# A change to a kernel

A Trainium2 kernel in raw Bass. Each change is traced through the code before it is run; then its result is given, and at the end why.

## The inputs

From the reference program:

~~~python
D_MODEL = 1024
BATCH = 1
SEQ = 128
DEPTH = 2
DEC_BATCH = 1
DEC_SEQ = 512
PAST_LEN = 128
GRID_W = 64
N_AB_LAYERS = (DEPTH + 1) // 2
N_CD_LAYERS = DEPTH // 2
MIX_WIDTH = D_MODEL
HEAD_DIM = 64
ROPE_THETA = 10000.0
RMS_EPS = 1e-6
Q_BLOCK = 128
CONV_W = 4
CONV_LEFT = 2
CONV_RIGHT = CONV_W - 1 - CONV_LEFT
LRU_WIDTH = MIX_WIDTH // 2
LRU_BLOCKS = 8
LRU_BW = LRU_WIDTH // LRU_BLOCKS
LRU_C = 8.0
DIFF_HEADS = (MIX_WIDTH // 2) // (2 * HEAD_DIM)
DIFF_QK = DIFF_HEADS * 2 * HEAD_DIM
DIFF_V = DIFF_HEADS * 2 * HEAD_DIM
IN_AB = 2 * LRU_WIDTH + 2 * DIFF_QK + DIFF_V
DELTA_HEADS = 4
DELTA_DK = (MIX_WIDTH // 2) // DELTA_HEADS
DELTA_DV = DELTA_DK
DELTA_WIDTH = DELTA_HEADS * DELTA_DV
DELTA_CONV_CH = 2 * DELTA_HEADS * DELTA_DK + DELTA_WIDTH
DELTA_CHUNK = 64
GQA_HEADS = (MIX_WIDTH // 2) // HEAD_DIM
GQA_KV_HEADS = 2
GQA_GROUP = GQA_HEADS // GQA_KV_HEADS
GQA_WIDTH = GQA_HEADS * HEAD_DIM
N_EXPERTS = 16
EC_CAPACITY_FACTOR = 2
EXPERT_FF = D_MODEL // 2
~~~

The reference program's inputs, by name, type and shape:

~~~text
x_prompt: float32 [1, 128, 1024]
x_sample: float32 [1, 512, 1024]
state_lru: float32 [1, 1, 2, 512]
cache_diff_k: float32 [1, 1, 128, 4, 2, 64]
cache_diff_v: float32 [1, 1, 128, 4, 128]
state_delta: float32 [1, 1, 2, 4, 128, 128]
cache_gqa_k: float32 [1, 1, 128, 2, 64]
cache_gqa_v: float32 [1, 1, 128, 2, 64]
c: float32 [1, 1024]
c_ctx: float32 [1024]
norm1_g: float32 [2, 1024]
norm2_g: float32 [2, 1024]
w_mod: float32 [2, 1024, 6144]
b_mod: float32 [2, 6144]
w_in_ab: float32 [1, 1024, 2560]
lru_conv_w: float32 [1, 4, 512]
lru_conv_b: float32 [1, 512]
lru_wa: float32 [1, 2, 8, 64, 64]
lru_ba: float32 [1, 2, 512]
lru_wi: float32 [1, 2, 8, 64, 64]
lru_bi: float32 [1, 2, 512]
lru_lam: float32 [1, 2, 512]
diff_q_gain: float32 [1, 64]
diff_k_gain: float32 [1, 64]
diff_lam: float32 [1, 4, 64]
diff_sub_gain: float32 [1, 128]
w_in_cd: float32 [1, 1024, 2832]
delta_conv_w: float32 [1, 4, 1536]
delta_a_log: float32 [1, 2, 4]
delta_dt_bias: float32 [1, 2, 4]
delta_norm_g: float32 [1, 128]
gqa_q_gain: float32 [1, 64]
gqa_k_gain: float32 [1, 64]
w_out: float32 [2, 1024, 1024]
router_w: float32 [2, 1024, 16]
exp_w1: float32 [2, 16, 1024, 512]
exp_w3: float32 [2, 16, 1024, 512]
exp_w2: float32 [2, 16, 512, 1024]
~~~

## The kernel

This version passes the check below. Parts that the changes do not touch are left out, as marked.

~~~python
from contextlib import ExitStack
import concourse.bass as bass
from concourse import mybir
F32 = mybir.dt.float32
U32 = mybir.dt.uint32
ACT = mybir.ActivationFunctionType
ALU = mybir.AluOpType
AX_X = mybir.AxisListType.X
P = 128
D = 1024
KD = D // P
NS, NP = 512, 128
T = NS + NP
NT = T // P
ST = NS // P
# ... lines 16 to 30 left out
class Units:
    def __init__(self, n=4):
        self.uses = [0] * n
        self.of = {}
        self.next = 0
    def add(self, name, pair=None):
# ... lines 37 to 39 left out
        self.uses[pair] += 1
        self.of[name] = (pair, self.uses[pair])
# ... lines 42 to 49 left out
def build(nc, io, outs):
    with ExitStack() as ctx:
        def sb(name, shape, dt=F32):
            return ctx.enter_context(nc.sbuf_tensor(name, shape, dt))
        sems = {}
        def S(name):
            if name not in sems:
                sems[name] = ctx.enter_context(nc.semaphore("s_" + name))
            return sems[name]
        PSUM = ctx.enter_context(nc.psum_tensor("pairs", [P, 4, 1024], F32))
        pair_full = [S(f"pair_full{i}") for i in range(4)]
        pair_free = [S(f"pair_free{i}") for i in range(4)]
        units = Units()
# ... lines 63 to 98 left out
        rows = ar(0, NT, D)
# ... lines 100 to 116 left out
        sps = sm[:, 200:208]
# ... lines 118 to 122 left out
        def take(pe, name, pair=None):
            pair, n = units.add(name, pair)
            if n > 1:
                pe.wait_ge(pair_free[pair], n - 1)
            return PSUM[:, pair, :]
        def finish(ins, name):
            ins.then_inc(pair_full[units.of[name][0]], 1)
        def filled(eng, name):
            pair, n = units.of[name]
            eng.wait_ge(pair_full[pair], n)
            return PSUM[:, pair, :]
        def release(ins, name):
            ins.then_inc(pair_free[units.of[name][0]], 1)
        def emptied(eng, name):
            pair, n = units.of[name]
            eng.wait_ge(pair_free[pair], n)
# ... lines 139 to 141 left out
        bank_of = lambda b: PSUM[:, b // 2, 512 * (b % 2):512 * (b % 2) + 512]
        def b_take(pe, name, b):
# ... lines 144 to 146 left out
            return bank_of(b)
        def b_finish(ins, name):
            ins.then_inc(bank_full[banks.of[name][0]], 1)
        def b_filled(eng, name):
            b, n = banks.of[name]
            eng.wait_ge(bank_full[b], n)
            return bank_of(b)
# ... lines 154 to 209 left out
        def setup_dma(act):
# ... lines 211 to 215 left out
            for t in range(ST):
                act.dma_start(rows[:, t, :], io["x_sample"][0, t * P:t * P + P, :]).then_inc(q, 16)
            act.dma_start(rows[:, ST, :], io["x_prompt"][0]).then_inc(q, 16)
# ... lines 219 to 236 left out
        def setup_gates_dma(act):
            q = S("late_here")
            for r in range(2):
                for i, w in enumerate(("lru_wa", "lru_wi")):
                    for half in range(2):
                        src = io[w][0, r].rearrange("(t h) c d -> h c t d", h=2)[half]
                        act.dma_start(wg[64 * half:64 * half + 64, 2 * r + i, :, 64 * half:64 * half + 64],
                                      src).then_inc(q, 16)
        LATE_ALL = 16 * (19 + 8)
        def setup_pe(pe):
            pe.wait_ge(S("cols_here"), 16 * 3)
            ps = take(pe, "cols")
            pe.transpose(ps[:, 0:P], ar(6000, 128), ident)
            finish(pe.transpose(ps[:, 512:628], ar(6200, 128)[0:116, :], ident[0:116, 0:116]), "cols")
# ... lines 251 to 253 left out
        def keep_busy(pe, ps, n):
            for _ in range(n):
                pe.matmul(ps[:, 0:512], ident, cst[:, 0:4, :].rearrange("p a b -> p (a b)"), start=True, stop=True)
        def flip_in_pe(pe, tag):
            for k in range(KD):
                ps = take(pe, (tag, k))
                for t in range(NT):
                    last = pe.transpose(ps[:, t * P:t * P + P], rows[:, t, k * P:k * P + P], ident)
                finish(last, (tag, k))
# ... lines 263 to 269 left out
        def softplus_act(act, step, x, e):
            step(act.activation(e, x, ACT.Abs))
            return act.activation(e, e, ACT.Exp, scale=-1.0)
# ... lines 273 to 294 left out
        def setup_late_act(act, step):
# ... lines 296 to 298 left out
            act.activation(sps[:, 2:4], sps[:, 0:2], ACT.Exp).then_inc(S("lam_exp"), 1)
# ... lines 300 to 307 left out
        def setup_late_dve(v, step):
# ... lines 309 to 319 left out
            v.tensor_reduce(sps[:, 0:2], ar(6400, 2, 64), AX_X, ALU.add).then_inc(S("lam_dot"), 1)
            v.wait_ge(S("lam_exp"), 1)
            step(v.tensor_tensor(sps[:, 4:5], sps[:, 3:4], sps[:, 2:3], ALU.subtract))
            step(v.tensor_scalar(nlam, sps[:, 4:5], -LAM_INIT, None, ALU.add))
# ... lines 324 to 334 left out
        def mod_rows_pe(pe, i, pair=None):
# ... lines 336 to 340 left out
            ps = take(pe, u, pair)
# ... lines 342 to 346 left out
            finish(last, u)
            chunk_last[c] = u
        def mod_turn_pe(pe, i, pair=None):
            emptied(pe, ("mod_rows", i))
            u = ("mod", i)
            ps = take(pe, u, pair)
            for f in range(4):
                last = pe.transpose(ps[:, f * P:f * P + P], mrow[i % 2][:, f * P:f * P + P], ident)
            finish(last, u)
# ... lines 356 to 360 left out
        def late_mod_rows(pe, i, j):
# ... lines 362 to 365 left out
            w, ps = chunk(all_mods[i]), bank_of(7)
# ... lines 367 to 430 left out
        def norm_pe(pe, l, n):
            u = ("nrm", l, n)
            ps = take(pe, u)
            if n:
                keep_busy(pe, ps, 2)
            pe.wait_ge(S("sq_add"), ADDS[l, n] + KD - 1)
            pe.matmul(ps[:, 0:NS], ones, ssum[:, 0:NS], start=True, stop=True)
            finish(pe.matmul(ps[:, NS:T], ones, ssum[:, NS:T], start=True, stop=True), u)
# ... lines 439 to 479 left out
        def proj_T_pe(pe, l, c):
            w = arrived(pe, ("in", l, c, 0))
            for f in range(4):
                u = ("pT", l, c, f)
                ps = take(pe, u)
                lhs = lambda k: w[:, k, f * P:f * P + P]
                if l == 0 and c == 0 and f == 0:
# ... lines 487 to 490 left out
                    finish(last, u)
                    continue
                mmk(pe, ps[:, 0:NS], lhs, lambda k: hT[:, k, 0:NS])
                finish(mmk(pe, ps[:, NS:T], lhs, lambda k: hT[:, k, NS:T]), u)
            chunk_last["in", l, c, 0] = u
        def proj_R_pe(pe, l, c):
            w = arrived(pe, ("in", l, c, 0))
            n = chunk_src(("in", l, c, 0))[1]
            for tp in range(3):
                u = ("pR", l, c, tp)
                ps = take(pe, u)
                if l == 1 and c == 4 and tp == 0:
                    keep_busy(pe, ps, 6)
# ... lines 504 to 508 left out
                    finish(last, u)
# ... lines 510 to 513 left out
                finish(last, u)
# ... lines 515 to 548 left out
        def conv_dve(v, step, out, src, w, b):
# ... lines 550 to 553 left out
            for tap in range(1, 4):
                ins = v.scalar_tensor_tensor(out=out, in0=src[:, tap:tap + UW], scalar=w(tap), in1=out,
# ... lines 556 to 559 left out
        def lru_pe(pe):
            pe.wait_ge(S("late_here"), LATE_ALL)
            for ct in range(4):
                pe.wait_ge(S("u_ready"), ct + 1)
                for q in range(4):
                    u = ("gate", ct, q)
                    ps = take(pe, u)
                    pe.matmul(ps[:, 0:NS], wg[:, q, ct, :], uT[:, ct, 0:NS], start=True, stop=True)
                    finish(pe.matmul(ps[:, NS:UW], wg[:, q, ct, :], uT[:, ct, NS:UW], start=True, stop=True), u)
# ... lines 569 to 574 left out
        def lru_act(act, step):
            act.wait_ge(S("qk_rows"), 1)
            for i in range(9):
                if i < 8:
# ... lines 579 to 590 left out
                    step(act.activation(a, tr, ACT.Exp, scale=hs[:, c8:c8 + 1], bias=hs[:, c8:c8 + 1]))
# ... lines 592 to 610 left out
        def lru_dve(v, step):
            filled(v, ("pR", 0, 4, 2))
            v.wait_ge(S("u_ready"), 4)
            for i in range(9):
# ... lines 615 to 622 left out
                if i >= 1:
# ... lines 624 to 630 left out
                    r = slice(None, None, 1 if d == 0 else -1)
# ... lines 632 to 638 left out
                    if d == 1:
# ... lines 640 to 643 left out
                        ins = v.tensor_tensor(hT[:, ct, :], hT[:, ct, :], ga[:, ct, :], ALU.mult)
# ... lines 645 to 669 left out
        aT = [ar(8192 + 640 * i, T) for i in range(2)]
        osb = qkv[:, :, 0:512]
        ITS = [(t, h) for t in range(NT) for h in range(4)]
# ... lines 673 to 698 left out
        def o_apply(v, step, x, rs, gain, gate_rows=None):
            x4 = x.rearrange("p (h d) -> p h d", d=P)
            step(v.tensor_tensor(x4, x4, rs.unsqueeze(2).broadcast_to((P, 4, P)), ALU.mult))
            ins = v.tensor_tensor(x4, x4, gain.unsqueeze(1).broadcast_to((P, 4, P)), ALU.mult)
            if gate_rows is not None:
                step(ins)
                ins = v.tensor_tensor(x, x, gate_rows, ALU.mult)
# ... lines 706 to 713 left out
        def diff_act(act, step):
# ... lines 715 to 717 left out
            def exps(i, c):
                n = T if ITS[i][0] < ST else P
                act.wait_ge(S("d_max"), 2 * i + c + 1)
                if i >= 2:
                    filled(act, ("daT", i - 2))
                u = ("ds", i, c)
                release(act.activation(pb[i % 2][:, c, 0:n], filled(act, u)[:, 0:n], ACT.Exp,
# ... lines 725 to 729 left out
            def turned(i):
                n = T if ITS[i][0] < ST else P
                u = ("daT", i)
                if i >= 2:
                    filled(act, ("do", i - 2))
                release(copy(act, aT[i % 2][:, 0:n], filled(act, u)[:, 0:n]), u)
            for i in range(len(ITS) + 4):
                if i < len(ITS):
                    exps(i, 0)
                if 0 <= i - 2 < len(ITS):
                    turned(i - 2)
                if i < len(ITS):
# ... lines 742 to 752 left out
            emptied(act, ("do", len(ITS) - 1))
# ... lines 754 to 767 left out
                mark(v).then_inc(S("qk_rows"), 1)
        def diff_dve(v, step):
            v.wait_ge(S("y_first"), 4)
            for tp in range(3):
                emptied(v, ("pR", 0, 4, tp))
            for h in range(4):
                release(v.tensor_copy(qT[:, h, :], filled(v, ("qT", h))[:, 0:T]), ("qT", h))
            def maxes(i, c):
                n = T if ITS[i][0] < ST else P
                if i >= 4:
                    emptied(v, ("ds", i - 4, 1))
                v.tensor_reduce(nmax(i, c), filled(v, ("ds", i, c))[:, 0:n], AX_X, ALU.max, negate=True)\
                    .then_inc(S("d_max"), 1)
            def combine(i):
                n = T if ITS[i][0] < ST else P
                emptied(v, ("ds", i, 0))
                emptied(v, ("ds", i, 1))
                step(v.reciprocal(rsum(i, 0, 2), psum_of(i, 0, 2)))
                step(v.scalar_tensor_tensor(out=ratio(i), in0=rsum(i, 1), scalar=nlam, in1=psum_of(i),
                                            op0=ALU.mult, op1=ALU.mult))
                v.scalar_tensor_tensor(out=pb[i % 2][:, 0, 0:n], in0=pb[i % 2][:, 1, 0:n], scalar=ratio(i),
                                       in1=pb[i % 2][:, 0, 0:n], op0=ALU.mult, op1=ALU.add).then_inc(S("d_comb"), 1)
            def rows_out(i):
                t, h = ITS[i]
                release(v.tensor_scalar(osb[:, t, h * P:h * P + P], filled(v, ("do", i))[:, 0:P], rsum(i), None,
                                        ALU.mult), ("do", i))
            for i in range(len(ITS) + 4):
                if 0 <= i - 4 < len(ITS):
                    rows_out(i - 4)
                if i < len(ITS):
                    maxes(i, 0)
                if i - 2 in MOD_AT:
                    late_mod_dve(v, step, MOD_AT[i - 2])
                if 0 <= i - 1 < len(ITS):
                    combine(i - 1)
                if i < len(ITS):
                    maxes(i, 1)
                if i >= 9 and i % 4 == 1:
                    t = i // 4 - 2
                    o_sum(v, t + 1, oscr, t)
            v.wait_ge(S("o_root"), 1)
            step(v.reciprocal(ssq[:, 0:16], ssq[:, 0:16]))
            o_apply(v, step, osb[:, 0, :], ssq[:, 0:4], dsg)
            o_apply(v, step, osb[:, 1, :], ssq[:, 4:8], dsg)
            o_sum(v, NT, oscr, ST)
            for t in (2, 3):
                o_apply(v, step, osb[:, t, :], ssq[:, 4 * t:4 * t + 4], dsg)
            v.wait_ge(S("o_root"), 2)
            step(v.reciprocal(ssq[:, 16:20], ssq[:, 16:20]))
            o_apply(v, step, osb[:, ST, :], ssq[:, 16:20], dsg)
        def diff_pe(pe):
            for tp in range(3):
                emptied(pe, ("pR", 0, 4, tp))
            pe.wait_ge(S("qk_rows"), 1)
            pe.wait_ge(S("late_here"), LATE_ALL)
            for h in range(4):
                u = ("kT", h)
                ps = take(pe, u)
                c = slice(h * P, h * P + P)
                pe.transpose(ps[:, 0:P], dk_c[:, c], ident)
                for t in range(NT):
                    last = pe.transpose(ps[:, (t + 1) * P:(t + 2) * P], kr[:, t, c], ident)
                finish(last, u)
                u = ("qT", h)
                ps = take(pe, u)
                for t in range(NT):
                    last = pe.transpose(ps[:, t * P:t * P + P], qr[:, t, c], ident)
                finish(last, u)
            emptied(pe, ("kT", 2))
            keep_busy(pe, PSUM[:, units.of["kT", 2][0], :], 3)
            for h in range(4):
                emptied(pe, ("kT", h))
                emptied(pe, ("qT", h))
            def scores(i, c):
                t, h = ITS[i]
                u = ("ds", i, c)
                ps = take(pe, u, c)
                q, k = qT[64 * c:64 * c + 64, h, t * P:t * P + P], kT[64 * c:64 * c + 64, h, :]
                if t < ST:
                    pe.matmul(ps[:, 0:512], q, k[:, 0:512], start=True, stop=True)
# ... lines 848 to 864 stand in the diff
                ps = take(pe, u, t % 4)
                for h in range(4):
                    last = pe.transpose(ps[:, h * P:h * P + P], osb[:, t, h * P:h * P + P], ident)
                finish(last, u)
            def turn(i):
                pe.wait_ge(S("d_comb"), i + 1)
                u = ("daT", i)
                ps = take(pe, u, 2)
                for j in range(NT if ITS[i][0] < ST else 1):
# ... lines 874 to 894 stand in the diff
            g.wait_ge(S("cache_k_ready"), 1)
            g.dma_start(outs["new_cache_diff_k"].rearrange("a b t h c d -> t (a b h c d)"), kr[:, ST, :])\
                .then_inc(S("caches"), 16)
            for tp in range(3):
                emptied(g, ("pR", 0, 4, tp))
            g.dma_start(outs["new_cache_diff_v"].rearrange("a b t h d -> t (a b h d)"), vr[:, ST, :])\
                .then_inc(S("caches"), 16)
            g.wait_ge(S("y_first"), 4)
            with nc.allow_non_contiguous_dma(reason="a small state"):
                g.dma_start(outs["new_state_lru"][0, 0].rearrange("r (c p) -> p (r c)", p=P), stl)\
                    .then_inc(S("caches"), 16)
        def out_pe(pe, l):
            if l == 0:
                pe.wait_ge(S("y_first"), 4)
                for t in range(NT):
                    emptied(pe, ("dyT", t))
            else:
                layer1_ready(pe)
            for c in range(2):
                w = arrived(pe, ("out", l, c, 0))
                for f in range(4):
                    u = ("out", l, 4 * c + f)
                    ps = take(pe, u)
                    lhs = lambda k: w[:, k, f * P:f * P + P]
                    mmk(pe, ps[:, 0:NS], lhs, lambda k: hT[:, k, 0:NS])
                    finish(mmk(pe, ps[:, NS:T], lhs, lambda k: hT[:, k, NS:T]), u)
                chunk_last["out", l, c, 0] = u
        def add_gated(v, l, m, k, ps, u):
            a, b = seg[0]
            v.scalar_tensor_tensor(out=xT[:, k, a:b], in0=ps[:, a:b], scalar=modt[:, l, 8 * m + k, 0:1],
                                   in1=xT[:, k, a:b], op0=ALU.mult, op1=ALU.add).then_inc(S("x_half"), 1)
            a, b = seg[1]
            release(v.scalar_tensor_tensor(out=xT[:, k, a:b], in0=ps[:, a:b], scalar=modt[:, l, 8 * m + k, 1:2],
                                           in1=xT[:, k, a:b], op0=ALU.mult, op1=ALU.add), u)
        def residual_dve(v, step, l, kind):
            nl, nn = (l, 1) if kind == "out" else (l + 1, 0)
            for k in range(KD):
                u = (kind, l, k)
                add_gated(v, l, 2 if kind == "out" else 5, k, filled(v, u), u)
                if k >= 2 and kind == "out":
                    norm_add(v, nl, nn, k - 1)
            if kind == "out":
                norm_add(v, nl, nn, KD - 1)
            v.wait_ge(S("x_half"), 8 * (2 * l + (1 if kind == "out" else 2)))
        lg = ar(18700, NT, NE)
        affT = ar(18800, T)[0:NE, :]
        g16 = ar(19500, CAP)[0:NE, :]
        i16 = ar(19600, CAP)[0:NE, :].bitcast(U32)
        i16f = ar(19700, CAP)[0:NE, :]
        gateT = ar(19968, NE)[0:CAP, :]
        idxT = ar(19984, NE)[0:CAP, :].bitcast(U32)
        hrow = ar(12800, NT, D)
        rows_m = ar(12800, NT, D)
        xrow = ar(12800, NT, D)
        grow = ar(17920, 2, D)
        def route_pe(pe, l):
            u = ("logit", l)
            ps = take(pe, u)
            keep_busy(pe, ps, 6)
            for k in range(KD):
                pe.wait_ge(S("h_ready"), 16 * (2 * l + 1) + 2 * k + 2)
                pe.matmul(ps[0:NE, 0:NS], wr[:, l, k, :], hT[:, k, 0:NS], start=(k == 0), stop=(k == KD - 1))
                last = pe.matmul(ps[0:NE, NS:T], wr[:, l, k, :], hT[:, k, NS:T], start=(k == 0), stop=(k == KD - 1))
            finish(last, u)
            for t in range(NT):
                u = ("hr", l, t)
                ps = take(pe, u)
                for k in range(KD):
                    last = pe.transpose(ps[:, k * P:k * P + P], hT[:, k, t * P:t * P + P], ident)
                finish(last, u)
                if t == 0:
                    emptied(pe, ("logit", l))
                    u = ("lrow", l)
                    ps = take(pe, u)
                    for j in range(NT):
                        last = pe.transpose(ps[:, NE * j:NE * j + NE], affT[:, j * P:j * P + P], ident[0:NE, 0:NE])
                    finish(last, u)
            pe.wait_ge(S("aff"), l + 1)
            u = ("affT", l)
            ps = take(pe, u)
            for t in range(NT):
                last = pe.transpose(ps[0:NE, t * P:t * P + P], lg[:, t, :], ident)
            finish(last, u)
            def residual_rows(tiles):
                for t in tiles:
                    u = ("xr", t)
                    ps = take(pe, u)
                    for k in range(KD):
                        last = pe.transpose(ps[:, k * P:k * P + P], xT[:, k, t * P:t * P + P], ident)
                    finish(last, u)
            if l == 1:
                pe.wait_ge(S("x_half"), 24)
                for k in range(4, KD):
                    emptied(pe, ("out", 1, k))
                residual_rows((0, 1, 2))
            pe.wait_ge(S("top"), l + 1)
            u = ("gi", l)
            ps = take(pe, u)
            pe.transpose(ps[0:CAP, 0:16], g16, ident[0:NE, 0:NE])
            finish(pe.transpose(ps[0:CAP, 16:32], i16f, ident[0:NE, 0:NE]), u)
            if l == 1:
                residual_rows((3, 4))
        def beside_first_pe(pe, l):
            if l == 0:
                return
            for g in range(2):
                u = ("grow", g)
                ps = take(pe, u, 1 + g)
                for k in range(KD):
                    col = modt[:, 1, 40 + k, g:g + 1].broadcast_to((P, P))
                    last = pe.matmul(ps[:, k * P:k * P + P], col, ident, start=True, stop=True)
                finish(last, u)
        def beside_first_act(act, l):
            if l == 0:
                return
            for g in range(2):
# ... lines 1011 to 1016 stand in the diff
                if t == 0:
                    act.wait_ge(S("lg_sub"), l + 1)
                    act.activation(lg, lg, ACT.Exp).then_inc(S("lg_exp"), 1)
            if l == 1:
                act.wait_ge(S("h_stored"), 32)
                for t in range(NT):
                    u = ("xr", t)
                    release(copy(act, xrow[:, t, :], filled(act, u)), u)
        def route_dve(v, step, l):
            u = ("logit", l)
            release(v.tensor_copy(affT, filled(v, u)[0:NE, 0:T]), u)
            u = ("lrow", l)
            ps = filled(v, u)[:, 0:80].rearrange("p (t e) -> p t e", e=NE)
            step(v.tensor_reduce(smx[:, 0:5], ps, AX_X, ALU.max))
            release(v.tensor_tensor(lg, ps, smx[:, 0:5].unsqueeze(2).broadcast_to((P, NT, NE)), ALU.subtract), u)
            emptied(v, u)
            mark(v).then_inc(S("lg_sub"), 1)
            v.wait_ge(S("lg_exp"), l + 1)
            step(v.tensor_reduce(smx[:, 5:10], lg, AX_X, ALU.add))
            step(v.reciprocal(smx[:, 5:10], smx[:, 5:10]))
            v.tensor_tensor(lg, lg, smx[:, 5:10].unsqueeze(2).broadcast_to((P, NT, NE)), ALU.mult)\
                .then_inc(S("aff"), 1)
            u = ("affT", l)
            release(v.tensor_copy(affT, filled(v, u)[0:NE, 0:T]), u)
            emptied(v, u)
            for (a, b), c0, rounds in ((seg[0], 0, CAPS // 8), (seg[1], CAPS, CAPP // 8)):
                for r in range(rounds):
                    c = slice(c0 + 8 * r, c0 + 8 * r + 8)
                    step(v.max(g16[:, c], affT[:, a:b]))
                    step(v.max_index(i16[:, c], g16[:, c], affT[:, a:b]))
                    step(v.match_replace(affT[:, a:b], g16[:, c], affT[:, a:b], -1.0))
            step(v.tensor_copy(i16f, i16))
            v.tensor_scalar(i16f[:, CAPS:CAP], i16f[:, CAPS:CAP], float(NS), None, ALU.add).then_inc(S("top"), 1)
            u = ("gi", l)
            ps = filled(v, u)
            step(v.tensor_copy(gateT, ps[0:CAP, 0:16]))
            release(v.tensor_copy(idxT, ps[0:CAP, 16:32]), u)
        def route_pool(g, l):
            for t in range(NT):
                emptied(g, ("hr", l, t))
            g.dma_start(DR["h", l].rearrange("(t p) d -> p t d", p=P), hrow).then_inc(S("h_stored"), 16)
        xe = [hflat[0:CAP, 1024 * i:1024 * i + 1024] for i in range(2)]
        ye = [hflat[0:CAP, 2048 + 1024 * i:3072 + 1024 * i] for i in range(2)]
        xeT = [ar(20000 + 640 * i, 2, 4 * CAP) for i in range(2)]
        hid = [ar(21280 + 320 * i, FT, CAP) for i in range(2)]
        slu = [hflat[:, 4096 + 320 * i:4416 + 320 * i].rearrange("p (f t) -> p f t", f=FT) for i in range(2)]
        PER = (1, 1, 2, 1)
        lin = [PSUM[:, 1, 0:FT * CAP].rearrange("p (f t) -> p f t", f=FT),
               PSUM[:, 2, :].rearrange("p (h b) -> p h b", h=2)[:, :, 0:2 * CAP].rearrange("p h (f t) -> p h f t", f=2)]
        lin_of = lambda j, f: lin[1][:, f // 2, f % 2, :] if j else lin[0][:, f, :]
        def moe_pe(pe, l):
            while units.next % 4:
                u = ("skip", l, units.next)
                take(pe, u)
                units.uses[units.of[u][0]] -= 1
            base = list(units.uses)
            moe_base[l] = base
            def take_at(pair, i, n):
                pe.wait_ge(pair_free[pair], i * PER[pair] + (base[pair] + n))
            def gather_T(i, par):
                pe.wait_ge(S(f"gathered{par}"), (i - par) * 8 + (16 + 128 * l))
                take_at(0, i, 0)
                ps = PSUM[:, 0, :]
                for k in range(KD):
                    o = 512 * (k // 4) + CAP * (k % 4)
                    last = pe.transpose(ps[:, o:o + CAP], xe[par][:, k::KD], ident[0:CAP, 0:CAP])
                last.then_inc(pair_full[0], 1)
            def expert(i, par, nxt):
                s = 3 - 3 * par
                w1, w3 = (slots[s + j].rearrange("p (k n) -> p k n", n=FF) for j in range(2))
                w2 = slots[s + 2].rearrange("p (k n) -> p k n", n=D)
                pe.wait_ge(pair_free[0], i + (base[0] + 1))
                for j, w in enumerate((w1, w3)):
                    pe.wait_ge(w_here[s + j], (i - par) * 8 + 16 * (slot_of["exp", l, s + j] + 1))
                    take_at(1 + j, i, 0)
                    for f in range(FT):
                        for k in range(KD):
                            rhs = xeT[par][:, k // 4, CAP * (k % 4):CAP * (k % 4) + CAP]
                            for c in range(0, P, 64):
                                last = pe.matmul(lin_of(j, f)[c:c + 64, :], w[:, k, f * P + c:f * P + c + 64], rhs,
# ... lines 1097 to 1103 left out
                for f0, f1 in ((0, 2), (2, FT)):
                    pe.wait_ge(pair_free[2], i * 2 + (base[2] + f1 // 2))
                    for half in range(2):
                        for f in range(f0, f1):
                            last = pe.matmul(PSUM[0:CAP, 3, 512 * half:512 * half + 512], hid[par][:, f, :],
                                             w2[:, f, 512 * half:512 * half + 512], start=(f == 0), stop=(f == FT - 1))
                last.then_inc(pair_full[3], 1)
            take_at(0, 0, 0)
            keep_busy(pe, PSUM[:, 0, :], 3)
            gather_T(0, 0)
            beside_first_pe(pe, l)
            base[1:] = units.uses[1:]
# ... lines 1116 to 1120 left out
            for pair in range(4):
                units.uses[pair] = base[pair] + NE * PER[pair]
        def moe_act_run(act, l):
            base = moe_base[l]
            def xt(i, par):
                act.wait_ge(pair_full[0], i + (base[0] + 1))
                ps = PSUM[:, 0, :].rearrange("p (a b) -> p a b", a=2)[:, :, 0:4 * CAP]
                act.activation(xeT[par], ps, ACT.Copy).then_inc(pair_free[0], 1)
            def expert(i, par, nxt):
                act.wait_ge(pair_full[1], i + (base[1] + 1))
                act.activation(slu[par], lin[0], ACT.Silu).then_inc(pair_free[1], 1)
# ... lines 1132 to 1135 left out
                act.activation(ye[par][:, 0:512], PSUM[0:CAP, 3, 0:512], ACT.Copy, scale=gateT[:, bass.ds(i, 1)])\
# ... lines 1137 to 1145 left out
        def moe_dve(v, l):
            base = moe_base[l]
            def expert(i, par):
                v.wait_ge(pair_free[1], i + (base[1] + 1))
                for h in range(2):
                    f = slice(2 * h, 2 * h + 2)
                    v.wait_ge(pair_full[2], i * 2 + (base[2] + h + 1))
                    v.tensor_tensor(hid[par][:, f, :], slu[par][:, f, :], lin[1][:, h], ALU.mult)\
                        .then_inc(pair_free[2], 1)
                v.wait_ge(pair_full[3], i + (base[3] + 1))
                v.wait_ge(S("y_low"), i + (16 * l + 1))
                v.tensor_scalar(ye[par][:, 512:1024], PSUM[0:CAP, 3, 512:1024], gateT[:, bass.ds(i, 1)], None,
                                ALU.mult).then_inc(pair_free[3], 1)
# ... lines 1159 to 1162 left out
        def moe_pool(g, l):
# ... lines 1164 to 1173 left out
            for e in range(NE):
                if e + 3 < NE:
                    gather(e + 3)
                g.wait_ge(pair_free[3], base[3] + e + 1)
# ... lines 1178 to 1231 left out
        def gather_sum_act(act, l):
            for par in range(2):
                act.wait_ge(S(f"y_room{par}"), 16 + 128 + 128 * l)
            for pair in range(4):
                act.wait_ge(pair_free[pair], moe_base[l][pair] + NE * PER[pair])
# ... lines 1237 to 1243 left out
        def sum_pe(pe, l):
            un = ("nrm", 1, 0)
            acc = take(pe, un, 3)
            keep_busy(pe, acc, 12)
            for k in range(KD + 3):
                if k < KD:
# ... lines 1250 to 1252 left out
                    ps = take(pe, u, k % 3)
                    for t in range(NT):
                        last = pe.transpose(ps[:, t * P:t * P + P], rows_m[:, t, k * P:k * P + P], ident)
                    finish(last, u)
# ... lines 1257 to 1261 left out
            finish(last, un)
# ... lines 1263 to 1293 left out
        gupper = PSUM[:, 3, :]
# ... lines 1295 to 1297 left out
        GP = [(t, m) for t in range(NT) for m in range(4)]
# ... lines 1299 to 1332 left out
        def gqa_rows_act(act, step, j):
            if j == 0:
                act.wait_ge(S("dl_lanes"), 9)
                act.activation(beta, beta, ACT.Tanh, scale=0.5).then_inc(S("dl_tanh"), 1)
                act.activation(anl.rearrange("p (e q) -> p e q", q=4), alog_e, ACT.Exp).then_inc(S("dl_tanh"), 1)
# ... lines 1338 to 1344 left out
        def gqa_act(act, step):
            for g in range(4):
                release(copy(act, gqT[:, g, :], filled(act, ("gqT", g))[:, 0:T]), ("gqT", g))
            def exps(j, e):
# ... lines 1349 to 1357 left out
                release(act.activation(gp[j % 2][:, e, 0:n], filled(act, u)[:, 0:n], ACT.Exp, bias=nmax(j, e),
# ... lines 1359 to 1371 left out
        def decay_dve(v, step):
# ... lines 1373 to 1376 left out
            for x in range(2):
                for c, r in enumerate((slice(0, CK), slice(CK, P))):
# ... lines 1379 to 1386 left out
            for c, r in enumerate((slice(0, CK), slice(CK, P))):
# ... lines 1388 to 1460 left out
        def gqa_pe(pe):
            pe.wait_ge(S("qk_rows"), 2)
            pe.wait_ge(S("gqa_cache"), 32)
            for g in range(4):
                u = ("gqT", g)
                ps = take(pe, u)
                for t in range(NT):
                    last = pe.transpose(ps[:, t * P:t * P + P], z2[:, t, 16 + g * P:16 + g * P + P], ident)
                finish(last, u)
            for n in range(2):
                u = ("gkT", n)
                ps = take(pe, u)
# ... lines 1473 to 1475 left out
                finish(last, u)
            emptied(pe, ("gqT", 2))
            keep_busy(pe, PSUM[:, units.of["gqT", 2][0], :], 3)
# ... lines 1479 to 1482 left out
            def scores(j, e):
                t, m = GP[j]
                u = ("gs", j, e)
                ps = take(pe, u, e)
                r = slice(64 * e, 64 * e + 64)
                q, k = gqT[r, m, t * P:t * P + P], gkT[r, m // 2, :]
                if t < ST:
                    pe.matmul(ps[:, 0:512], q, k[:, 0:512], start=True, stop=True)
                    finish(pe.matmul(ps[:, 512:T], q, k[:, 512:T], start=True, stop=True), u)
                else:
                    finish(pe.matmul(ps[:, 0:P], q, k[:, T:768], start=True, stop=True), u)
            def turn(j, e):
                nk = NT if GP[j][0] < ST else 1
                pe.wait_ge(S("g_norm"), 2 * j + e + 1)
                u = ("gaT", j)
                ps = take(pe, u, 2) if e == 0 else PSUM[:, 2, :]
                for b in range(nk):
                    k = e * nk + b
# ... lines 1501 to 1504 left out
                    if k == (5 if nk == NT else 1):
                        finish(ins, u)
                    elif k == 9:
                        ins.then_inc(S("g_rest"), 1)
            def rows(j):
                t, m = GP[j]
                nk = NT if t < ST else 1
                if j:
                    pe.wait_ge(S("g_result_read"), j)
                emptied(pe, ("gaT", j))
                if nk == NT:
                    pe.wait_ge(S("g_rest_read"), j + 1)
                o = 64 * (m // 2)
                for b in range(nk):
                    vals = z2[:, ST, 656 + o:720 + o] if t == ST else \
                        gv_c[:, o:o + HD] if b == 0 else z2[:, b - 1, 656 + o:720 + o]
                    for e in range(2):
                        last = pe.matmul(gupper[64 * e:64 * e + 64, 512:640], vals,
                                         gaT[j % 2][:, (e * nk + b) * P:(e * nk + b + 1) * P], start=(b == 0),
                                         stop=(b == nk - 1))
                last.then_inc(S("g_result"), 1)
            pe.wait_ge(pair_free[3], units.uses[3])
            for i in range(len(GP) + 2):
# ... lines 1528 to 1530 left out
                if 0 <= i - 2 < len(GP):
                    rows(i - 2)
# ... lines 1533 to 1543 left out
        HALF = [slice(0, CK), slice(CK, P)]
# ... lines 1545 to 1585 left out
        two_of = lambda e: PSUM[:, e, :].rearrange("p (k x) -> p k x", k=2)[:, :, 0:256]
        two_of64 = lambda e: two_of(e).rearrange("p k (h c) -> p k h c", c=CK)
        def conv_pe(pe):
            for ct in range(12):
                pe.wait_ge(S("cv_silu"), ct + 1)
                u = ("cvT", ct)
                ps = take(pe, u)
# ... lines 1593 to 1601 left out
                finish(last, u)
# ... lines 1603 to 1628 left out
        def decay_pe(pe):
            pe.wait_ge(S("dl_g"), 1)
            ps = take(pe, "G")
# ... lines 1632 to 1637 left out
            finish(last, "G")
            for j in range(2):
                pe.wait_ge(S("dl_diag"), j + 1)
                u = ("dec", j)
                finish(dec_sums(pe, take(pe, u, 2 + j), j), u)
        def delta_pe(pe):
            conv_pe(pe)
            for p in range(4):
                pe.wait_ge(pair_free[p], units.uses[p])
# ... lines 1647 to 1675 left out
            def am(j):
# ... lines 1677 to 1680 left out
                ps, pt = bank_of(2 * (j % 2)), b_take(pe, ut, 2 * (j % 2) + 1)
# ... lines 1682 to 1698 left out
            def level_x(j, s):
                b_emptied(pe, ("w", j, s))
                ut = ("xT", j, s)
                ps, pt = bank_of(2 * (j % 2)), b_take(pe, ut, 2 * (j % 2) + 1)
# ... lines 1703 to 1726 left out
            def spare():
                if banks.uses[7]:
                    pe.wait_ge(bank_free[7], banks.uses[7])
                keep_busy(pe, bank_of(7), 1)
# ... lines 1731 to 1749 left out
            def state_b(j):
# ... lines 1751 to 1756 left out
                ps = bank_of(7)
# ... lines 1758 to 1772 left out
            keep_busy(pe, bank_of(7), 6)
            for m in TILE_ORDER[:2]:
                kq(m)
                keep_busy(pe, bank_of(7), 1)
                kk(m)
            keep_busy(pe, bank_of(7), 2)
# ... lines 1779 to 1818 left out
            pe.wait_ge(bank_free[6], banks.uses[6])
            keep_busy(pe, bank_of(6), 6)
            pe.wait_ge(S("o_done"), 10)
            for b in range(8):
                pe.wait_ge(bank_free[b], banks.uses[b])
            for b in range(4):
                u = ("cyT", b)
                ps = take(pe, u)
# ... lines 1827 to 1832 left out
                finish(last, u)
        qsq, ksq = ar(18040, NT * 4, P), ar(2560, NT * 4, P)
        heads5 = lambda x: x.rearrange("p (t h) d -> p t h d", h=4)
        def decay_exp(act, j):
            (emptied if j < 2 else b_emptied)(act, ("dec", j))
            act.activation(decays(j), decays(j), ACT.Exp).then_inc(S("dl_exp"), 1)
        def decay_act(act):
            act.wait_ge(S("dl_gsm"), 1)
            act.activation(eG, gsm[:, 0:40], ACT.Exp).then_inc(S("dl_eg"), 1)
            act.activation(eGL, eGL, ACT.Exp).then_inc(S("dl_eg"), 1)
            act.activation(gsm[:, 80:160], gsm[:, 80:160], ACT.Exp).then_inc(S("dl_eg"), 1)
# ... lines 1844 to 2326 left out
    same = i // CK == j // CK
# ... lines 2328 to 2345 left out
~~~

## The check

Each version is built for the chip and then run in the instruction-level simulator with its race detector on. The run must end, and the outputs must be finite and agree with the reference within bounds. A version can fail by a data race, a semaphore race, a deadlock, NaN or inf, wrong values, a read of memory that it has not written, or a refusal by the build. The simulator fills memory that was never written with NaN and refuses most reads of bytes that still belong to an earlier tile. The race detector takes semaphore waits and drains, with what follows from them, as order. Queue order serves between TensorE's matmuls and transposes, except in the row-tile case below; on another engine it does not order a compute instruction's write after an earlier compute instruction's read, whatever the distance. It also counts as data races, when nothing orders them, two engines on one PSUM bank and 32-partition quadrant, reads included; two matmuls from different row tiles of one tiling mode into one bank and quadrant; and two Pool instructions in which different Q7 cores both read or both write the same 16 partitions, the cores being counted from each operand's start partition. A wait on an engine's compute instruction covers its earlier compute instructions. Most reads of SBUF or PSUM bytes last written under another tensor's name are refused, padding included.

## Change 1, to the kernel above

~~~diff
--- before.py
+++ after.py
@@ -848,17 +848,25 @@
                     finish(pe.matmul(ps[:, 512:T], q, k[:, 512:T], start=True, stop=True), u)
                 else:
                     finish(pe.matmul(ps[:, 0:P], q, k[:, T:768], start=True, stop=True), u)
-            def rows(i):
+            def rows(i, half):
                 t, h = ITS[i]
                 nk = NT if t < ST else 1
                 u = ("do", i)
-                ps = take(pe, u, 3)
-                emptied(pe, ("daT", i))
+                r = slice(64 - 64 * half, 128 - 64 * half)
+                if half == 0:
+                    take(pe, u, 3)
+                    emptied(pe, ("daT", i))
+                else:
+                    pe.wait_ge(S("d_half"), i + 1)
                 for j in range(nk):
                     vals = vr[:, ST, h * P:h * P + P] if t == ST else \
                         dv_c[:, h * P:h * P + P] if j == 0 else vr[:, j - 1, h * P:h * P + P]
-                    last = pe.matmul(ps[:, 0:P], aT[i % 2][:, j * P:j * P + P], vals, start=(j == 0), stop=(j == nk - 1))
-                finish(last, u)
+                    last = pe.matmul(PSUM[:, 3, 0:P], aT[i % 2][r, j * P:j * P + P], vals[r], start=(half == j == 0),
+                                     stop=(half == 1 and j == nk - 1))
+                if half == 1:
+                    finish(last, u)
+                else:
+                    last.then_inc(S("d_half"), 1)
             def dy_turn(t):
                 pe.wait_ge(S("o_done"), t + 1)
                 u = ("dyT", t)
@@ -874,21 +882,27 @@
                     last = pe.transpose(ps[:, j * P:j * P + P], pb[i % 2][:, 0, j * P:j * P + P], ident)
                 finish(last, u)
             pe.wait_ge(pair_free[3], units.uses[3])
+            pe.wait_ge(pair_free[2], units.uses[2])
             for i in range(len(ITS) + 3):
+                if 0 <= i - 3 < len(ITS):
+                    rows(i - 3, 0)
                 if i < len(ITS):
                     scores(i, 0)
                 if 0 <= i - 2 < len(ITS):
                     turn(i - 2)
+                if i < 2:
+                    keep_busy(pe, PSUM[:, 2, :], 3 if i == 0 else 2)
                 if i - 1 in MOD_AT:
                     late_mod_turn(pe, MOD_AT[i - 1], mrow[MOD_AT[i - 1] % 2])
                 if i < len(ITS):
                     scores(i, 1)
                 if 0 <= i - 3 < len(ITS):
-                    rows(i - 3)
+                    rows(i - 3, 1)
                 if i in MOD_AT:
                     late_mod_rows(pe, MOD_AT[i], 0)
                     late_mod_rows(pe, MOD_AT[i], 1)
             pe.wait_ge(bank_free[7], banks.uses[7])
+            keep_busy(pe, bank_of(7), 3)
             for t in range(NT):
                 dy_turn(t)
         def layer0_outputs(g):
@@ -1011,6 +1025,7 @@
                 u = ("grow", g)
                 release(copy(act, grow[:, g, :], filled(act, u)), u)
         def route_act(act, step, l):
+            act.activation(sps[:, 6:7], sps[:, 0:1], ACT.Exp)
             for t in range(NT):
                 u = ("hr", l, t)
                 release(copy(act, hrow[:, t, :], filled(act, u)), u)
~~~

### Trace

1. The hunks in order.
- Hunk 1: `rows(i)` becomes `rows(i, half)`. The contraction is split over partitions `r` of `aT[i % 2]` and `vals`, into `PSUM[:, 3, 0:P]` (bank 6). New semaphore `d_half`. The `start` and `stop` flags change.
- Hunk 2: a new wait on `pair_free[2]`. `rows(i - 3, 0)` goes at the head of the trip and `rows(i - 3, 1)` in the old place. `keep_busy` is added on `PSUM[:, 2, :]` for i < 2 and on `bank_of(7)` after the loop.
- Hunk 3: a ScalarE Exp from `sps[:, 0:1]` into `sps[:, 6:7]` at the head of `route_act`.

2. Slices and flags. `r = slice(64 - 64 * half, 128 - 64 * half)` gives 64:128 for half 0 and 0:64 for half 1. Together they cover all 128 key partitions. `aT[..][r, ...]` and `vals[r]` start at the same partition, 64 or 0, which is a legal row tile position.
`half == j == 0` chains to `half == j and j == 0`, so it is true only for half 0, j 0. For item 0 (t=0, nk=5) there are ten matmuls, the first with start and the tenth with stop. For item 19 (t=4, nk=1), half 0 has start and half 1 has stop. Each output is 128 partitions by 128 columns. The sum equals the old one up to rounding.

3. Can another matmul clear the bits of bank 6 between the halves? The Trainium skill, "PSUM — Partial Sum Buffer", states that a first matmul clears the bits of the bank holding its output, and only that bank.
Between the halves stand `scores(i, 0)` (pair 0, banks 0 and 1), `turn` (pair 2, banks 4 and 5), `late_mod_turn` and `scores(i, 1)` (pair 1). The `keep_busy` on pair 2 runs only for i < 2, before the first `rows` at i = 3.
The body of `late_mod_turn` is left out. The printed neighbours `late_mod_rows` (`bank_of(7)`) and `pe.wait_ge(bank_free[7], ...)` use bank 7, which `bank_of` maps to `PSUM[:, 3, 512:1024]`. The printed lines put no start matmul in bank 6 inside the group.

4. Do the two row tiles collide in bank 6? Half 0 uses rows 64 to 127 and half 1 uses rows 0 to 63, both writing bank 6 on all four quadrants, so queue order does not serve.
Half 0 ends with `last.then_inc(S("d_half"), 1)`, and half 1 begins with `pe.wait_ge(S("d_half"), i + 1)`. The values are 1 for item 0, 11 for item 10 and 20 for item 19. Only TensorE increments this semaphore, once per item, on the last matmul. The Trainium skill, "TensorE: Matmul & The Clock Gate", states that matmuls complete in program order, so that increment covers the whole half.
From half 1 of item i to half 0 of item i+1: `finish(last, u)` raises `pair_full[3]`, `rows_out` waits in `filled`, reads, and releases `pair_free[3]`. Then `take(pe, u, 3)` waits for n − 1. This chain orders the opposite direction. For item 0, `pe.wait_ge(pair_free[3], units.uses[3])` precedes it.

5. Does the earlier position of half 0 deadlock? In trip i, `rows(i - 3, 0)` waits for the release of ("do", i − 4) and of ("daT", i − 3), now before `scores(i, 0)`.
VectorE: `rows_out(i - 4)` is the first call of its trip i. It needs ("do", i − 4) filled, which TensorE did in trip i − 1. VectorE's trip i − 1 needs scores (i − 1, 0) and (i − 1, 1), the exps of i − 2, and `emptied ("ds", i − 5, 1)`. All stem from TensorE trips up to i − 1.
ScalarE: `turned(i - 3)` runs in its trip i − 1, after `exps(i - 1, 0)`. That call needs `d_max` at 2(i − 1) + 1, from `maxes(i - 1, 0)`, and ("daT", i − 3) filled by `turn(i - 3)` in TensorE trip i − 1. `turned(i - 3)` needs ("do", i − 5) filled, from trip i − 2.
With i = 3: ("daT", 0) is filled in trip 2 and copied in ScalarE trip 2 after `exps(2, 0)`, needing `d_max` 5. With i = 22: `rows(19, 0)` needs `turned(19)` (ScalarE trip 21) and `rows_out(18)` (VectorE trip 22 of 24). Nothing here depends on TensorE trip i. The rest of ScalarE's trip and `late_mod_dve` are left out.

6. Reads of `aT`. Half 0 waits on `emptied(pe, ("daT", i))`, and half 1 follows it on the same engine. The overwrite in `turned(i + 2)` waits on `filled(act, ("do", i))`, which is still raised by the last matmul of half 1. That matmul covers the earlier reads of both halves.

7. `keep_busy` on pair 2 writes `ps[:, 0:512]`, bank 4. Could a reader of an earlier unit still be there? `pe.wait_ge(pair_free[2], units.uses[2])` waits until every earlier use of pair 2 is released, the same form as the line above it for pair 3. The loop `emptied(pe, ("kT", h))`, `("qT", h)` already waited for those units.
The next writer is `turn(0)` at i = 2, full 128-row transposes on TensorE, in queue order. ScalarE reads pair 2 only after `finish` of that turn, and that wait covers the earlier matmuls. No semaphore count changes, since `keep_busy` takes no unit.

8. `keep_busy(pe, bank_of(7), 3)` follows `pe.wait_ge(bank_free[7], banks.uses[7])`. VectorE may still read ("do", 19) at `[:, 0:P]`, which is bank 6, a different bank. `bank_of(7)` has 512 columns, so `ps[:, 0:512]` fits.
The next users of pair 3 are `dy_turn(3)`, writing columns 0 to 511 (bank 6) after `take`, and later TensorE work behind it. Readers of bank 7 come after a `finish` later in TensorE's queue.

9. The new Exp. `sps = sm[:, 200:208]`, so column 6 is in bounds. It reads `sps[:, 0:1]`, written by `v.tensor_reduce(sps[:, 0:2], ...).then_inc(S("lam_dot"), 1)`. ScalarE's `setup_late_act` already reads `sps[:, 0:2]`; its wait lies in left-out lines, and `route_act` comes far later on that engine, since `nlam` feeds `combine`.
Is column 6 in use elsewhere? The printed lines use columns 0 to 4 only; other uses would be in left-out lines.
The write happens twice, at l = 0 and l = 1, with no semaphore on it. Between them ScalarE waits on `pair_full` and similar values that follow from releases on later ScalarE copies such as ("hr", 0, t). A wait on an engine's compute instruction covers its earlier compute instructions, so the second write is ordered after the first. The value is the same Exp that `sps[:, 2:3]` holds, and no printed line reads column 6.

10. Weighing. No printed line yields a certain fault. The riskiest new access is the 0:64 row tile accumulating into bank 6 after the 64:128 row tile, closed by `pe.wait_ge(S("d_half"), i + 1)`, with `take(pe, u, 3)` closing the reverse direction. The remaining risks lie in left-out lines: the body of `late_mod_turn` and other uses of `sps`. The version is expected to pass.

Verdict before the run: it passes the check (chance of passing: 80 in 100).

### Result

The version passed the check. It also gave the right result on a Trainium2 chip.

## Why change 1 passed

A near version failed with a data race:

~~~text
PsumBankConflict: PSUM bank conflict (core 0): PE WRITE(pairs) and the earlier PE WRITE(pairs) both use PSUM bank 6, partitions 0-31, and nothing orders them: the earlier instruction is PE instruction #566 and engine PE is only synchronized with PE instructions through #561. PSUM collision: two Tensor Engine matmuls from different row tiles (stationary operands at SBUF partitions 64 and 0, tiling mode 64x128) write the same PSUM bank quadrant (partitions 0-127 and 0-127) without ordering. The PE array runs different row tiles of one tiling mode concurrently; on trn2 this is NRT error 1004 (PSUM_COLLISION) at 4 or more fp32 columns per matmul and silently wrong sums at 1-2 columns.
[cut]
~~~

From that version to this one:

~~~diff
--- before.py
+++ after.py
@@ -857,4 +857,6 @@
                     take(pe, u, 3)
                     emptied(pe, ("daT", i))
+                else:
+                    pe.wait_ge(S("d_half"), i + 1)
                 for j in range(nk):
                     vals = vr[:, ST, h * P:h * P + P] if t == ST else \
@@ -864,4 +866,6 @@
                 if half == 1:
                     finish(last, u)
+                else:
+                    last.then_inc(S("d_half"), 1)
             def dy_turn(t):
                 pe.wait_ge(S("o_done"), t + 1)
@@ -1022,4 +1026,5 @@
                 release(copy(act, grow[:, g, :], filled(act, u)), u)
         def route_act(act, step, l):
+            act.activation(sps[:, 6:7], sps[:, 0:1], ACT.Exp)
             for t in range(NT):
                 u = ("hr", l, t)
~~~

The danger lay in `rows(i, half)`. The contraction is split into a row tile at SBUF partitions 64:128 (half 0) and one at 0:64 (half 1). Both accumulate into `PSUM[:, 3, 0:P]`, which is bank 6, on all 128 partitions. The kernel before the change used one full-height tile there, so queue order sufficed.

The deciding rule is in the Trainium skill, "PSUM — Partial Sum Buffer": different row tiles may not access one bank at the same time, and software must synchronize them. The check and the message state the same rule.

The near version lacked `last.then_inc(S("d_half"), 1)` and `pe.wait_ge(S("d_half"), i + 1)`. Its message names bank 6, stationary operands at partitions 64 and 0, and tiling mode 64x128. Instruction #566 is therefore likely a half 0 matmul, and the later write likely a half 1 matmul; TensorE was synchronized with itself only through #561.

Here the increment sits on the last matmul of half 0 and reaches i + 1, from 1 to 20 over the 20 items, before half 1 starts. The reverse order, half 1 of one item before half 0 of the next, comes from `finish`, the read and release in `rows_out`, and `take(pe, u, 3)`. The run on the chip gave the right result as well.

The trace in hindsight. The forecast was right. Step 4 decided it: it named the two row tiles in bank 6 and closed them with the `d_half` increment and wait, the lines whose absence failed the near version. Step 3 inferred the bank of `late_mod_turn` from its neighbours, step 5 rested on left-out parts of ScalarE's trip and `late_mod_dve`, and step 9 on the unprinted `lam_dot` wait and unseen uses of `sps`. The pass and the correct values settle these doubts: no start matmul broke the bank 6 sum, the earlier half 0 did not deadlock, and the new Exp raised no race.

To carry over. When a contraction is split into row tiles of one tiling mode that accumulate into one PSUM bank and quadrant, check that a semaphore on the last matmul of one tile is awaited, or an explicit drain stands, before the other starts, and that the return to the first tile is ordered too. Check also that only the first matmul carries start and that no other start lands in that bank and quadrant in between.
